# A change to a kernel

A Trainium2 kernel in raw Bass. Each change is traced through the code before it is run; then its result is given, and at the end why.

## The inputs

From the reference program:

~~~python
D_MODEL = 1024
BATCH = 1
SEQ = 512
DEPTH = 4
CTX_LEN = 256
GRID_W = 64
N_MIXERS = 3
EPS = 1e-6
GDN_HEAD_DIM = 128
GDN_QK_HEADS = D_MODEL // GDN_HEAD_DIM
GDN_V_HEADS = 2 * GDN_QK_HEADS
GDN_KEY_DIM = GDN_QK_HEADS * GDN_HEAD_DIM
GDN_VAL_DIM = GDN_V_HEADS * GDN_HEAD_DIM
GDN_CONV_DIM = 2 * GDN_KEY_DIM + GDN_VAL_DIM
GDN_IN_DIM = GDN_CONV_DIM + GDN_VAL_DIM + 4 * GDN_V_HEADS
GDN_CONV_WIDTH = 4
GDN_CHUNK = 64
LRU_WIDTH = D_MODEL
LRU_BLOCKS = 8
LRU_BLOCK = LRU_WIDTH // LRU_BLOCKS
LRU_CONV_WIDTH = 4
LRU_C = 8.0
ATT_HEAD_DIM = 64
ATT_Q_HEADS = D_MODEL // ATT_HEAD_DIM
ATT_KV_HEADS = ATT_Q_HEADS // 4
ATT_GROUP = ATT_Q_HEADS // ATT_KV_HEADS
ATT_Q_DIM = ATT_Q_HEADS * ATT_HEAD_DIM
ATT_KV_DIM = ATT_KV_HEADS * ATT_HEAD_DIM
ATT_IN_DIM = 2 * ATT_Q_DIM + 2 * ATT_KV_DIM
ATT_WINDOW = 128
ATT_BLOCK = 128
ROPE_BASE = 10000.0
N_GDN_LAYERS = (DEPTH + 2) // 3
N_LRU_LAYERS = (DEPTH + 1) // 3
N_ATT_LAYERS = DEPTH // 3
~~~

The reference program's inputs, by name, type and shape:

~~~text
x: float32 [1, 512, 1024]
c: float32 [1, 1024]
ctx: float32 [1, 256, 1024]
c_ctx: float32 [1024]
ada_w: float32 [4, 1024, 3072]
ada_b: float32 [4, 3072]
norm_pre: float32 [4, 1024]
norm_post: float32 [4, 1024]
gdn_w_in: float32 [2, 1024, 6208]
gdn_conv_w: float32 [2, 4, 4096]
gdn_a_log: float32 [2, 2, 16]
gdn_dt_bias: float32 [2, 2, 16]
gdn_g_norm: float32 [2, 128]
gdn_w_out: float32 [2, 2048, 1024]
lru_w_in: float32 [1, 1024, 2048]
lru_conv_w: float32 [1, 4, 1024]
lru_conv_b: float32 [1, 1024]
lru_w_ra: float32 [1, 2, 8, 128, 128]
lru_b_ra: float32 [1, 2, 1024]
lru_w_ri: float32 [1, 2, 8, 128, 128]
lru_b_ri: float32 [1, 2, 1024]
lru_lam: float32 [1, 2, 1024]
lru_w_out: float32 [1, 1024, 1024]
att_w_in: float32 [1, 1024, 2560]
att_sinks: float32 [1, 16]
att_w_out: float32 [1, 1024, 1024]
~~~

## The kernel

This version passes the check below. Parts that the changes do not touch are left out, as marked.

~~~python
from contextlib import ExitStack
import numpy as np
import concourse.bass as bass
from concourse import mybir
F32 = mybir.dt.float32
U32 = mybir.dt.uint32
BF16 = mybir.dt.bfloat16
ACT = mybir.ActivationFunctionType
ALU = mybir.AluOpType
AX = mybir.AxisListType
ds = bass.ds
D = 1024
# ... lines 13 to 15 left out
T = CTX + SEQ
NT = T // P
CT = CTX // P
DEPTH = 4
# ... lines 20 to 25 left out
AKV, AGRP, AHD, WIN = 4, 4, 64, 128
# ... lines 27 to 70 left out
    def at(self, h, k=None):
# ... lines 72 to 176 left out
def start_phase(env):
# ... lines 178 to 190 left out
    def sync(sp):
# ... lines 192 to 196 left out
        for name, blk, row, n in loads:
            src = flat_dram(a[name]).rearrange("(r q) -> r q", q=P)
            for i in range(0, n, P):
                m = min(P, n - i)
                sp.dma_start(v.rows[row:row + m, blk + i // P, :], src[i:i + m, :]).then_inc(loaded.sem, 16)
# ... lines 202 to 204 left out
    def vector(dve):
        dve.memset(v.rows, 0.0).then_inc(cleared.sem, 1)
# ... lines 207 to 218 left out
    def tensor(pe):
        pe.wait_ge(loaded.sem, loaded.at(0))
        for b in range(5):
            mm = pe.transpose(env.ps[:, b // 4, (b % 4) * P:(b % 4 + 1) * P], v.rows[:, b, :], env.ident)
# ... lines 223 to 239 left out
ADA_ARENA = [("w", (ADA_CHUNKS, KD, 512)), ("cc", (KD, 32)), ("part", (2, 512)), ("sel", (2,)), ("rows", (5, P)), ("junk", (2, D))]
# ... lines 241 to 406 left out
class ModRows:
# ... lines 408 to 419 left out
    def load_cond(self, sp):
        for s, name in enumerate(("c", "c_ctx")):
            sp.dma_start(self.cond[:, s], flat_dram(self.env.a[name]).partition_broadcast(P)).then_inc(*self.cond_ld.up(s))
    def load(self, eng, m):
        if m >= ADA_TILES:
            return
        i = m % len(self.tiles)
        eng.wait_ge(self.summed.sem, self.summed.at(m - len(self.tiles), 1))
        eng.dma_start(self.tiles[i], self.env.a["ada_t"][self.layer - ADA_LAYERS, m * P:(m + 1) * P]).then_inc(*self.tile_ld[i].up(m))
# ... lines 429 to 442 left out
    def add_up(self, act, m, s):
        act.wait_ge(self.product_done.sem, self.product_done.at(m, s))
        act.activation(self.term(m, s), self.term(m, s), ACT.Copy,
                       accum_out=self.env.mod[:, self.layer, m, s:s + 1]).then_inc(*self.summed.up(m, s))
# ... lines 447 to 467 left out
    plan, done, uses, before, last_in = {}, {}, [], {}, {}
# ... lines 469 to 494 left out
        at = 0
# ... lines 496 to 514 left out
        spent, goal, at = 0.0, 0.0, 0
# ... lines 516 to 529 left out
def gdn_phase(env, l, j):
# ... lines 531 to 546 left out
    plan, done, uses, before = fill_plan(last)
# ... lines 548 to 556 left out
    t_mm = seq("t_mm", [(k,) for k in ("rows", "turn", "total")])
# ... lines 558 to 655 left out
    def sync(sp):
# ... lines 657 to 685 left out
        for d in BOTH:
            sp.dma_start(a["sums"][d], R2[32 * d:32 * d + 16]).then_inc(*t_row.up(d, 0))
            sp.dma_start(a["rows"][d], R5[32 * d:32 * d + 16]).then_inc(*t_row.up(d, 1))
        sp.wait_ge(t_row.sem, t_row.at(1, 1))
        load_g(0)
        for n in SLOTS:
            m = n + 1
            if 0 <= m < GU:
                sp.wait_ge(ro.sem, ro.at(m - 2, NT - 1, 1))
                sp.wait_ge(qdd.sem, qdd.at(m - 1, 1))
                for d in BOTH:
                    sp.dma_start(flat(QD[m % 2][d]), a["rows"][d, m].partition_broadcast(P)).then_inc(*eg.up(m, d))
# ... lines 698 to 725 left out
    def tensor(pe):
# ... lines 727 to 742 left out
        def fill(n, use, i, steps):
# ... lines 744 to 749 left out
            if use[0] in "XVZ":
                slot = "XVZ".index(use[0])
# ... lines 752 to 890 left out
        project(pe, env, 4, (0, 1)).then_inc(*t_mm.up("rows"))
# ... lines 892 to 908 left out
    def scalar(act):
# ... lines 910 to 1042 left out
        for n in SLOTS:
            m = n + 1
            for p in range(POS):
# ... lines 1046 to 1055 left out
                elif n > -2 and p in EXP_AT and n + 2 in U:
                    decay(n + 2, EXP_AT.index(p))
# ... lines 1058 to 1068 left out
    def vector(dve):
# ... lines 1070 to 1105 left out
        dve.wait_ge(t_mm.sem, t_mm.at("rows"))
# ... lines 1107 to 1115 left out
        dve.tensor_tensor(R0, R0, R1, ALU.add).then_inc(*t_dve.up("sp"))
        dve.wait_ge(t_dve.sem, t_dve.at("sp"))
# ... lines 1118 to 1306 left out
def lru_phase(env, l):
# ... lines 1308 to 1537 left out
    def vector(dve):
# ... lines 1539 to 1580 left out
                dve.wait_ge(pa.sem, pa.at(n - 1, 2))
            else:
                dve.wait_ge(pad.sem, pad.at(0, 1))
            dve.wait_ge(gd.sem, gd.at(n - 2, 3))
            dve.wait_ge(iu.sem, iu.at(n - 2, 1, 1))
            dve.tensor_scalar(acc, src[:, 0:CONVW], convt[:, 0, n:n + 1], env.vec[:, 0, CB_ROW + n:CB_ROW + n + 1],
                              ALU.mult, ALU.add).then_inc(*cv.up(n, 0))
            for w in range(1, 4):
                dve.wait_ge(cv.sem, cv.at(n, w - 1))
                dve.scalar_tensor_tensor(acc, src[:, w:w + CONVW], convt[:, w, n:n + 1], acc,
                                         ALU.mult, ALU.add).then_inc(*cv.up(n, w))
        def recur(n):
            A, B = v.a[n % 2], v.t[n % 2]
            for d in range(2):
                dve.wait_ge(ex.sem, ex.at(n, d))
                dve.wait_ge(sq.sem, sq.at(n, d))
                dve.scalar_tensor_tensor(B[:, d], A[:, d], 1.0, B[:, d], ALU.add, ALU.mult).then_inc(*bd.up(n, d, 0))
                dve.wait_ge(bd.sem, bd.at(n, d, 0))
                dve.wait_ge(iu.sem, iu.at(n, d, 1))
                dve.tensor_tensor(B[:, d], B[:, d], v.i[n % 2][:, d], ALU.mult).then_inc(*bd.up(n, d, 1))
            dve.wait_ge(bd.sem, bd.at(n, 1, 1))
            dve.tensor_tensor_scan(v.h0, A[:, 0], B[:, 0], 0.0, ALU.mult, ALU.add).then_inc(*scn.up(n, 0))
            rev = lambda x, t0, t1: x[:, t0:t1][:, ::-1]
            dve.tensor_tensor_scan(rev(v.h1, 0, CTX), rev(A[:, 1], 0, CTX), rev(B[:, 1], 0, CTX), 0.0,
                                   ALU.mult, ALU.add).then_inc(*scn.up(n, 1))
            dve.wait_ge(scn.sem, scn.at(n, 1))
            dve.tensor_tensor_scan(rev(v.h1, CTX, T), rev(A[:, 1], CTX, T), rev(B[:, 1], CTX, T),
                                   v.h1[:, 0:1], ALU.mult, ALU.add).then_inc(*scn.up(n, 2))
            dve.wait_ge(scn.sem, scn.at(n, 2))
            dve.wait_ge(st.sem, st.at(n - 2))
            dve.tensor_tensor(v.gt[n % 2], v.h0, v.h1, ALU.add).then_inc(*og.up(n, 0))
            dve.wait_ge(og.sem, og.at(n, 0))
            dve.wait_ge(sgd.sem, sgd.at(n))
            dve.tensor_tensor(v.gt[n % 2], v.gt[n % 2], v.sg[n % 2], ALU.mult).then_inc(*og.up(n, 1))
        def add(n, which):
            dve.wait_ge(pk.sem, pk.at(n, {2: 2, 7: 5, 4: 4}[which]))
            if which == 2:
                for to, of in pieces(H0):
                    ins = dve.tensor_tensor(v.pad[(n + 1) % 2][:, to], v.pad[(n + 1) % 2][:, to], v.first[:, of], ALU.add)
            else:
                to = v.sg[n % 2][:, H1 if which == 7 else H0]
                ins = dve.tensor_tensor(to, to, v.kw if which == 7 else v.ku, ALU.add)
            ins.then_inc(*pa.up(n, which))
        def add_up(n):
            (ua, ub), (za, zb) = ((t[:, 0:KD2], t[:, KD2:]) for t in (w_u(n + 1), env.W[:, 2 + n % 2]))
            dve.wait_ge(wz[n % 2].sem, wz[n % 2].at(n))
            dve.wait_ge(pd.sem, pd.at(n - 2, 3))
            dve.tensor_tensor(sum_of(n, 1), za, zb, ALU.add).then_inc(*sums.up(n, 1))
            dve.wait_ge(wu[(n + 1) % 2].sem, wu[(n + 1) % 2].at(n + 1))
            dve.wait_ge(sums.sem, sums.at(n, 1))
            dve.tensor_tensor(sum_of(n, 2), sum_of(n, 1), ua, ALU.subtract).then_inc(*sums.up(n, 2))
            dve.tensor_tensor(za, ua, za, ALU.subtract).then_inc(*sums.up(n, 3))
            dve.wait_ge(sums.sem, sums.at(n, 2))
            dve.tensor_tensor(sum_of(n, 4), ub, sum_of(n, 2), ALU.subtract).then_inc(*sums.up(n, 4))
        add_up(0)
        conv_u(0)
        for n in range(LRU_N + 1):
            if n in JOINT:
                add(n, 2)
            if n + 1 in JOINT:
                add_up(n + 1)
            if n:
                recur(n - 1)
            if n in JOINT:
                add(n, 7)
                add(n, 4)
                conv_u(n + 1)
    def gpsimd(pool):
        pool.tensor_tensor(h1, env.hT[:, 0:KD2, H1], env.hT[:, 0:KD2, H0], ALU.subtract).then_inc(*h1form.up(1))
        for n in N:
            for d in range(2):
                pool.wait_ge(sig.sem, sig.at(n, 2 * d + 1, 1))
                for i, (t0, t1) in enumerate(PARTS):
                    x = v.i[n % 2][:, d, t0:t1]
                    pool.tensor_tensor(x, x, u_part(n, i), ALU.mult).then_inc(*iu.up(n, d, i))
    return dict(sync=sync, tensor=tensor, scalar=scalar, vector=vector, gpsimd=gpsimd)
ATT_STEP = 2 * NT
ATT_COST = {"0": (1,) * 8, "1": (2,) * 8, "kd0": (1,), "kd1": (2,), "kp": (2,), "vt": (0.26,) * 6, "qp0": (2,), "qp1": (2,)}
ATT_USES = ("KV0", "KV1", "Q00", "kd0", "Q01", "kd1", "kp", "vt", "Q10", "qp0", "Q11", "Z00", "qp1", "Z01", "Z10", "Z11")
ATT_THIRDS = (5, 3, 3)
# ... lines 1661 to 1669 stand in the diff
        uses = [(w - 1 if use[:2] == "Z1" else w, use) for use in ATT_USES]
        uses = [(g, use) for g, use in uses if 0 <= g < AKV]
        order += uses
        steps = [(g, use, i, c) for g, use in uses for i, c in enumerate(ATT_COST.get(use, ATT_COST.get(use[-1])))]
        last = {use: max(i for _, u, i, c in steps if u == use) for g, use in uses}
        slots = range(ATT_STEP * (w - 1), ATT_STEP * w) if w < AKV else range(ATT_STEP * (w - 1), ATT_Z_LAST + 1)
        each = sum(step[3] for step in steps) / len(slots)
        spent, goal, at = 0.0, 0.0, 0
        for p in slots:
            for third in range(3):
                goal += each * ATT_THIRDS[third] / sum(ATT_THIRDS)
                here = []
                while at < len(steps) and (spent < goal - 1e-6 or (p == slots[-1] and third == 2)):
                    g, use, i, c = steps[at]
                    here.append((g, use, i, i == last[use]))
                    spent += c
                    at += 1
                plan[p, third] = here
                done[p, third] = [(gg, use) for gg, use, i, end in here if end]
        assert at == len(steps)
    return plan, done, order
def att_phase(env, l):
    a = env.a
    j = 0
    SC = AHD ** -0.5
    both = [("q", (2, T)), ("k", (T,)), ("sz", (2, T)), ("gt", (2, T)), ("vt", (NT, AHD))]
    v = carve(env, [(name + "1", shape) for name, shape in both] + [
                    ("rot", (SEQ,)), ("sk", (16,)), ("mx", (2, 4)), ("nm", (2, 4)), ("se", (2, 4)), ("es", (2, 4)),
                    ("sums", (2, 4)), ("rec", (2, 4)), ("s", (4, 640), 2), ("pt", (5, 512), 2), ("bandb", (2, P)),
                    ("dup", (2, AHD)), ("pdup", (2, AHD)), ("rot", (SEQ,)), ("kv", (T,))] + [(name + "0", shape) for name, shape in both] +
              [("cond", (2, D)), ("wt", (D,), 3), ("prod", (D,), 1)])
    v.update({name: [v[name + "0"], v[name + "1"]] for name, _ in both})
    ow, ogated = out_blocks(env)
    out_ld = [Seq(env, f"out_ld{k}", [("w",), ("g",)], 16) for k in range(KD)]
    env.out_ready = out_ready = [(sig, sig.at("g")) for sig in out_ld]
    env.out_ld = out_ld
    w_out = a["att_w_out"][j].rearrange("(k p) n -> p k n", p=P)
    plan, done, order = att_plan()
    seq = lambda name, keys, step=1: Seq(env, "att_" + name, keys, step)
    G = range(AKV)
    TILES = range(AKV * NT)
    PAIRS = range(AKV * ATT_STEP)
    SLOTS = range(-ATT_STEP, AKV * ATT_STEP + 4)
    on_dve = ("kd1", "kp", "qp0", "qp1")
    before = {key: order[i - 2] if i >= 2 else (-1, order[i][1]) for i, key in enumerate(order)}
    def window(t):
        if t < CT:
            return None
        return max(t - 1, CT), min(t + 1, NT - 1)
    def blocks(t):
        w = window(t)
        return list(range(CT)) + (list(range(w[0], w[1] + 1)) if w else [])
    blocks_of = [(n, i) for n in TILES for i in range(len(blocks(n % NT)))]
    skl = seq("sink_ld", [("all",)], 16)
    rows = ModRows(env, DEPTH - 1, v.cond, v.wt, v.prod)
    cst = seq("cst", [(k,) for k in ("band", "dup0", "dup1", "pdup0", "pdup1")])
    wkv = Seq(env, "gdn_w_v", [(g, i) for g in G for i in range(2)], 16)
    wq = Seq(env, "gdn_w_x", [(g, u) for g in G for u in range(2)], 16)
    wz = [seq("w_z", [(g,) for g in G], 16), Seq(env, "gdn_w_z", [(g,) for g in G], 16)]
    st = Seq(env, "gdn_st", [(g,) for g in G], 16)
    ad = Seq(env, "gdn_fill_done", order)
    aev = Seq(env, "gdn_fill_kept", [key for key in order if key[1] not in on_dve])
    dev = seq("fill_dve", [key for key in order if key[1] in on_dve])
    cosd = seq("cos", [(g, u) for g in G for u in range(2)])
    rad = seq("rope", [(g, k) for g in G for k in ("k", 0, 1)])
    szd = Seq(env, "lru_silu_z", [(g,) for g in G])
    sc = seq("scores", [(p, i) for p in PAIRS for i in range(2)])
    mxd = seq("max", [(p, i) for p in PAIRS for i in range(2)])
    nmd = seq("negmax", [(p, i) for p in PAIRS for i in range(2)])
    ex = seq("exp", [(p, i) for p in PAIRS for i in range(2)])
    sed = seq("sink_arg", [(n,) for n in TILES])
    esd = seq("sink_exp", [(n,) for n in TILES])
    den = seq("den", [(n, k) for n in TILES for k in ("sum", "rec")])
    nrm = seq("prob", [(n, r) for n in TILES for r in range(AGRP)])
    tp = seq("turn", blocks_of)
    te = seq("turned", blocks_of)
    pv = seq("values", [(n,) for n in TILES])
    og = seq("gated", [(n,) for n in TILES])
    gm = Seq(env, "gdn_og", [(g,) for g in G])
    QC, KC, VC, ZC = 0, 1024, 1280, 1536
    def pair_cols(w, i):
        return env.ps[:, 2 * i:2 * i + 2, :].rearrange("p a b -> p (a b)")[:, 0:w]
    def fill_bank(use):
        return 6 + ATT_USES.index(use) % 2
    def turns_at(p, part):
        n = (p - 2) // 2
        if not 0 <= n < AKV * NT:
            return []
        i = part if p % 2 == 0 else 2 + part
        if p % 2 == 0 and part == 2:
            return []
        return [(n, i)] if i < len(blocks(n % NT)) else []
    def evict_source(use):
        b = fill_bank(use)
        return env.ps[:, b, 0:CTX] if use[-1] == "0" and use[0] in "KQZk" else env.ps[:, b, 0:SEQ]
    def lanes(use):
        return slice(0, CTX) if use[-1] == "0" else slice(CTX, T)
    first_kv = flat(v.s[0])[:, 0:D].rearrange("p (k n) -> p k n", k=KD)
    def load_first(sp):
        wk = a["att_w_in"][j].rearrange("(k p) n -> p k n", p=P)
        sp.dma_start(first_kv[:, :, 0:AHD], wk[:, :, KC:KC + AHD]).then_inc(*wkv.up(0, 0))
        sp.dma_start(first_kv[:, :, AHD:P], wk[:, :, VC:VC + AHD]).then_inc(*wkv.up(0, 1))
    env.lead[l] = (load_first, first_kv, wkv.sem, wkv.at(0, 1), fill_bank("KV1"))
    def sync(sp):
        wk = a["att_w_in"][j].rearrange("(k p) n -> p k n", p=P)
        def load_z(g, u):
            c = ZC + (2 * g + u) * P
            sp.dma_start(env.W[:, 3 + u], wk[:, :, c:c + P]).then_inc(*wz[u].up(g))
        def load_w(k):
            sp.dma_start(ow(k), w_out[:, k]).then_inc(*out_ld[k].up("w"))
        def load_out(k):
            load_w(k)
            sp.dma_start(ogated(k), a["scratch"][k]).then_inc(*out_ld[k].up("g"))
        def store(g):
            sp.wait_ge(gm.sem, gm.at(g))
            sp.wait_ge(st.sem, st.at(g - 1))
            sp.dma_start(a["scratch"][2 * g:2 * g + 2].rearrange("u p t -> p u t"), v.gt[g % 2]).then_inc(*st.up(g))
        def load(g, kind):
            if kind == "KV":
                sp.dma_start(env.W[:, 0, :, 0:AHD], wk[:, :, KC + g * AHD:KC + (g + 1) * AHD]).then_inc(*wkv.up(g, 0))
                sp.dma_start(env.W[:, 0, :, AHD:P], wk[:, :, VC + g * AHD:VC + (g + 1) * AHD]).then_inc(*wkv.up(g, 1))
            for u in range(2):
                if kind == "Q":
                    c = QC + (2 * g + u) * P
                    sp.dma_start(env.W[:, 1 + u], wk[:, :, c:c + P]).then_inc(*wq.up(g, u))
# ... lines 1795 to 1809 stand in the diff
                store(g - 2)
            if g >= 1:
                sp.wait_ge(ad.sem, ad.at(g - 1, "Z11"))
                load_z(g, 1)
        sp.wait_ge(rows.summed.sem, rows.summed.at(ADA_TILES - 1, 1))
        sp.wait_ge(st.sem, st.at(AKV - 3))
        for k in range(3):
            load_out(k)
        store(AKV - 2)
        sp.wait_ge(st.sem, st.at(AKV - 2))
        sp.wait_ge(pv.sem, pv.at(NT * (AKV - 1) - 1))
        sp.wait_ge(sc.sem, sc.at(ATT_STEP * (AKV - 1) - 1, 1))
        sp.wait_ge(rad.sem, rad.at(AKV - 1, 1))
        sp.wait_ge(ad.sem, ad.at(AKV - 1, "vt"))
        for k in range(3, ATT_AHEAD):
            load_out(k)
        load_w(ATT_AHEAD)
        sp.wait_ge(og.sem, og.at(NT * AKV - 1))
        store(AKV - 1)
        sp.wait_ge(st.sem, st.at(AKV - 1))
    def tensor(pe):
        ps = env.ps
        pe.wait_ge(cst.sem, cst.at("pdup1"))
        def fill(g, use, i, end):
            b = fill_bank(use)
            if i == 0:
                prev = before[g, use]
                sig = dev if prev[1] in on_dve else aev
                pe.wait_ge(sig.sem, sig.at(*prev))
            if use[0] in "KQZ":
                slot = 0 if use[0] == "K" else (1 if use[0] == "Q" else 3) + int(use[1])
                if i == 0 and use[-1] == "0":
                    if use[0] == "Z":
                        pe.wait_ge(wz[int(use[1])].sem, wz[int(use[1])].at(g))
                    else:
                        sig = wkv if use[0] == "K" else wq
                        pe.wait_ge(sig.sem, sig.at(g, 1))
                t0, t1 = PARTS[int(use[-1])]
                if (g, use) == (0, "KV1") and i < KD - 1:
                    return
                w = first_kv if (g, slot) == (0, 0) else env.W[:, slot]
                mm = pe.matmul(ps[:, b, 0:t1 - t0], w[:, i, :], env.hT[:, i, t0:t1], start=(i == 0), stop=(i == KD - 1))
            elif use == "vt":
                mm = pe.transpose(ps[:, b, i * AHD:(i + 1) * AHD], v.kv[AHD:P, i * P:(i + 1) * P], env.ident[AHD:P, AHD:P])
            elif use[0] == "k":
                pe.wait_ge(aev.sem, aev.at(g, "KV1"))
                src = v.kv[0:AHD, lanes(use)]
                mm = pe.matmul(ps[:, b, 0:CTX if use == "kd0" else SEQ], flat(v.pdup if use == "kp" else v.dup)[0:AHD], src,
                               start=True, stop=True)
            else:
                u = int(use[2])
                pe.wait_ge(aev.sem, aev.at(g, f"Q{u}1"))
                mm = pe.matmul(ps[:, b, 0:SEQ], env.perm, v.q[g % 2][:, u, CTX:T], start=True, stop=True)
            if end:
                mm.then_inc(*ad.up(g, use))
        def scores(p):
            g, t, pair = p // ATT_STEP, p % ATT_STEP // 2, p % 2
            if p % ATT_STEP == 0:
                pe.wait_ge(rad.sem, rad.at(g, 1))
                pe.wait_ge(aev.sem, aev.at(g, "Q11"))
            pe.wait_ge(ex.sem, ex.at(p - 1, 1))
            w = len(blocks(t)) * P
            segs = [(0, 0, CTX)]
            if window(t):
                lo, hi = window(t)
                segs.append((CTX, lo * P, (hi + 1 - lo) * P))
            edges = [(at, e) for at, e, there in ((CTX, 0, w > CTX and lo < t), (w - P, 1, w > CTX and hi > t)) if there]
            pieces = [(x, k0 + x - x0, min(x0 + n, 512 if x < 512 else 1024) - x) for x0, k0, n in segs
                      for x in ([x0] if x0 + n <= 512 else [x0, 512])]
            for x, k, m in pieces:
                for i in range(2):
                    rows = slice(i * AHD, (i + 1) * AHD)
                    mm = pe.matmul(ps[:, 2 * i + x // 512, x % 512:x % 512 + m], v.q[g % 2][rows, pair, t * P:(t + 1) * P],
                                   v.k[g % 2][rows, k:k + m], start=True, stop=True)
                    if x + m == w and not edges:
                        mm.then_inc(*sc.up(p, i))
            for i in range(2):
                for at, edge in edges:
                    mm = pe.matmul(ps[:, 2 * i + at // 512, at % 512:at % 512 + P], env.identb[:], v.bandb[:, edge],
                                   start=False, stop=True, skip_group_check=True)
                if edges:
                    mm.then_inc(*sc.up(p, i))
        def turn(n, i):
            at = blocks_of.index((n, i))
            if i == 0:
                pe.wait_ge(nrm.sem, nrm.at(n, AGRP - 1))
            if at >= 1:
                pe.wait_ge(te.sem, te.at(*blocks_of[at - 1]))
            for r in range(AGRP):
                o = (r % 2) * 256 + (r // 2) * P
                mm = pe.transpose(ps[:, 4, o:o + P], v.s[n % 2][:, r, i * P:(i + 1) * P], env.ident)
            mm.then_inc(*tp.up(n, i))
        def values(n):
            bl = blocks(n % NT)
            pe.wait_ge(te.sem, te.at(n, len(bl) - 1))
            pe.wait_ge(aev.sem, aev.at(n // NT, "vt"))
            pe.wait_ge(og.sem, og.at(n - 1))
            for i, kt in enumerate(bl):
                for half in range(2):
                    mm = pe.matmul(ps[half * AHD:(half + 1) * AHD, 5, 0:256], v.vt[n // NT % 2][:, kt, :],
                                   v.pt[n % 2][:, i, half * 256:(half + 1) * 256], start=(i == 0), stop=(i == len(bl) - 1))
            mm.then_inc(*pv.up(n))
        def forward(lo, hi):
            for at in range(lo, hi):
                k, i = at // 2, at % 2
                if at == 0:
                    pe.wait_ge(aev.sem, aev.at(AKV - 1, "Z11"))
                pe.wait_ge(out_ready[k][0].sem, out_ready[k][1])
                pe.matmul(ps[:, 6 + i, :], ogated(k)[:, CT * P:(CT + 1) * P], ow(k)[:, i * 512:(i + 1) * 512], start=(k == 0), stop=False)
        given = 0
        for p in SLOTS:
            if p in PAIRS:
                scores(p)
            if p % 2 == 0 and 0 <= (p - 4) // 2 < AKV * NT:
                values((p - 4) // 2)
            for third in range(3):
                for use in plan.get((p, third), []):
                    fill(*use)
                if third == 0:
                    forward(given, given + ATT_OUT.get(p, 0))
                    given += ATT_OUT.get(p, 0)
                for n, i in turns_at(p, third):
                    turn(n, i)
        assert given == 2 * ATT_AHEAD
    def scalar(act):
        ps = env.ps
        def keep(g, use):
            act.wait_ge(ad.sem, ad.at(g, use))
            src = evict_source(use)
            if use[0] == "K":
                act.wait_ge(ad.sem, ad.at(g - 1, "vt"))
                act.copy(v.kv[:, lanes(use)], src).then_inc(*aev.up(g, use))
            elif use[0] == "Q":
                act.wait_ge(sc.sem, sc.at(ATT_STEP * (g - 1) - 1, 1))
                act.activation(v.q[g % 2][:, int(use[1]), lanes(use)], src, ACT.Copy, scale=SC).then_inc(*aev.up(g, use))
            elif use == "kd0":
                act.wait_ge(sc.sem, sc.at(ATT_STEP * (g - 1) - 1, 1))
                act.copy(v.k[g % 2][:, 0:CTX], src).then_inc(*aev.up(g, use))
            elif use == "vt":
                act.wait_ge(pv.sem, pv.at(NT * (g - 1) - 1))
                act.copy(v.vt[g % 2], ps[:, fill_bank(use), 0:NT * AHD].rearrange("p (t e) -> p t e", t=NT)).then_inc(*aev.up(g, use))
            else:
                act.wait_ge(gm.sem, gm.at(g - 2))
                act.copy(v.sz[g % 2][:, int(use[1]), lanes(use)], src).then_inc(*aev.up(g, use))
        def exps(p):
            g, t, pair = p // ATT_STEP, p % ATT_STEP // 2, p % 2
            n = p // 2
            w = len(blocks(t)) * P
            for i in range(2):
                r = 2 * pair + i
                act.wait_ge(nmd.sem, nmd.at(p, i))
                if r == 0:
                    act.wait_ge(tp.sem, tp.at(n - 2, len(blocks((n - 2) % NT)) - 1))
                    act.wait_ge(den.sem, den.at(n - 2, "rec"))
                act.activation(v.s[n % 2][:, r, 0:w], pair_cols(w, i), ACT.Exp, bias=v.nm[:, n % 2, r:r + 1],
                               accum_out=v.sums[:, n % 2, r:r + 1]).then_inc(*ex.up(p, i))
            if pair == 1:
# ... lines 1967 to 1982 stand in the diff
                for n, i in turns_at(p, third):
                    act.wait_ge(tp.sem, tp.at(n, i))
                    act.wait_ge(pv.sem, pv.at(n - 2))
                    act.copy(v.pt[n % 2][:, i], ps[:, 4, :]).then_inc(*te.up(n, i))
            if p in (ATT_STEP - 1, 2 * ATT_STEP - 1, 3 * ATT_STEP - 1, ATT_Z_LAST):
                g = p // ATT_STEP
                act.wait_ge(aev.sem, aev.at(g, "Z11"))
                act.activation(v.sz[g % 2], v.sz[g % 2], ACT.Silu).then_inc(*szd.up(g))
    def vector(dve):
        ps = env.ps
        dve.tensor_copy(v.bandb, env.band.rearrange("p (a b) -> p a b", a=3)[:, 0:3:2]).then_inc(*cst.up("band"))
        for u in range(2):
            dve.tensor_copy(v.dup[0:AHD, u], env.ident[0:AHD, 0:AHD]).then_inc(*cst.up(f"dup{u}"))
        for u in range(2):
            dve.tensor_copy(v.pdup[0:AHD, u], env.perm[0:AHD, 0:AHD]).then_inc(*cst.up(f"pdup{u}"))
        dve.wait_ge(skl.sem, skl.at("all"))
        def rope(g, use):
            dve.wait_ge(ad.sem, ad.at(g, use))
            src = evict_source(use)
            if use == "kd1":
                dve.wait_ge(sc.sem, sc.at(ATT_STEP * (g - 1) - 1, 1))
                dve.tensor_tensor(v.k[g % 2][:, CTX:T], src, env.cos, ALU.mult).then_inc(*dev.up(g, use))
            else:
                last_add = {"kp": (g - 1, 1), "qp0": (g, "k"), "qp1": (g, 0)}[use]
                dve.wait_ge(rad.sem, rad.at(*last_add))
                dve.tensor_tensor(v.rot, src, env.sin, ALU.mult).then_inc(*dev.up(g, use))
        def maxima(p):
            g, t, pair = p // ATT_STEP, p % ATT_STEP // 2, p % 2
            n = p // 2
            w = len(blocks(t)) * P
            for i in range(2):
                r = 2 * pair + i
                dve.wait_ge(sc.sem, sc.at(p, i))
                if r == 0:
                    dve.wait_ge(esd.sem, esd.at(n - 2))
                dve.tensor_reduce(v.mx[:, n % 2, r:r + 1], pair_cols(w, i), AX.X, ALU.max).then_inc(*mxd.up(p, i))
                dve.wait_ge(mxd.sem, mxd.at(p, i))
                dve.tensor_scalar(v.nm[:, n % 2, r:r + 1], v.mx[:, n % 2, r:r + 1], v.sk[:, 4 * g + r:4 * g + r + 1], -1.0,
                                  ALU.max, ALU.mult).then_inc(*nmd.up(p, i))
            if pair == 1:
                dve.wait_ge(nmd.sem, nmd.at(p, 1))
                dve.tensor_tensor(v.se[:, n % 2], v.sk[:, 4 * g:4 * g + 4], v.nm[:, n % 2], ALU.add).then_inc(*sed.up(n))
        def normalise(n):
            w = len(blocks(n % NT)) * P
            dve.wait_ge(esd.sem, esd.at(n))
            dve.tensor_tensor(v.rec[:, n % 2], v.sums[:, n % 2], v.es[:, n % 2], ALU.add).then_inc(*den.up(n, "sum"))
            dve.wait_ge(den.sem, den.at(n, "sum"))
            dve.reciprocal(v.rec[:, n % 2], v.rec[:, n % 2]).then_inc(*den.up(n, "rec"))
            dve.wait_ge(den.sem, den.at(n, "rec"))
            for r in range(AGRP):
                s = v.s[n % 2][:, r, 0:w]
                dve.tensor_scalar(s, s, v.rec[:, n % 2, r:r + 1], None, ALU.mult).then_inc(*nrm.up(n, r))
        def gate(n):
            g, t = n // NT, n % NT
            c = slice(t * P, (t + 1) * P)
            dve.wait_ge(pv.sem, pv.at(n))
            if t == 0:
                dve.wait_ge(st.sem, st.at(g - 2))
            if g < AKV - 1 or t == 0:
                dve.tensor_copy(v.gt[g % 2][:, :, c], ps[:, 5, 0:256].rearrange("p (i n) -> p i n", i=2)).then_inc(*og.up(n))
                return
            if t == 1:
                dve.wait_ge(szd.sem, szd.at(g))
            dve.tensor_tensor(v.gt[g % 2][:, :, c], ps[:, 5, 0:256].rearrange("p (i n) -> p i n", i=2),
                              v.sz[g % 2][:, :, c], ALU.mult).then_inc(*og.up(n))
        for p in SLOTS:
            if p == MOD_SLOT:
                rows.finish(dve)
            if p in PAIRS:
                maxima(p)
            if p % 2 == 0 and 0 <= (p - 4) // 2 < AKV * NT:
                gate((p - 4) // 2)
            if p % 2 and p in PAIRS:
                normalise(p // 2)
            for third in range(3):
                for g, use in done.get((p, third), []):
                    if use in on_dve:
                        rope(g, use)
    def gpsimd(pool):
        def gate(g):
            c = slice(0, P if g == AKV - 1 else T)
            pool.wait_ge(szd.sem, szd.at(g))
            pool.wait_ge(og.sem, og.at(NT * g + (0 if g == AKV - 1 else NT - 1)))
# ... lines 2066 to 2072 stand in the diff
            pool.wait_ge(dev.sem, dev.at(g, "kp"))
            pool.tensor_tensor(k, k, v.rot, ALU.add).then_inc(*rad.up(g, "k"))
            for u in range(2):
                for m in ((at + 2,), (at + 3, at + 4))[u]:
                    rows.multiply(pool, m)
                q = v.q[g % 2][:, u, CTX:T]
                pool.wait_ge(ad.sem, ad.at(g, f"qp{u}"))
                pool.tensor_tensor(q, q, env.cos, ALU.mult).then_inc(*cosd.up(g, u))
# ... lines 2081 to 2087 stand in the diff
        gate(AKV - 1)
    return dict(sync=sync, tensor=tensor, scalar=scalar, vector=vector, gpsimd=gpsimd)
OUT_AHEAD = 2
LRU_AHEAD = 6
TAIL_K, TAIL_LEFT, TAIL_SUM = 15, 40, 48
OUT_TURN = {(2, 3): 0, (3, 1): 1, (3, 3): 2, (4, 2): 3, (5, 2): 4}
TAIL_TURN = {(4, 1): 2, (4, 3): 3, (5, 2): 4}
TAIL_TURN_AT = {5: 0, 8: 1}
OUT_ORDER = ("Y0", "Y1", "X0", "X1", "E0", "Y2", "E1", "X2", "E2", "Y3", "X3", "E3", "Y4", "X4", "E4", "Y5", "X5", "E5")
TAIL_ORDER = ("Y0", "Y1", "X0", "X1", "E0", "E1", "Y2", "X2", "Y3", "X3", "E2", "E3", "Y4", "X4", "E4", "Y5", "X5", "E5")
def out_blocks(env):
    at = lambda k: env.arena_w // 8 * 8 - (k + 1) * (D + T)
    return (lambda k: env.arena[:, at(k):at(k) + D]), (lambda k: env.arena[:, at(k) + D:at(k) + D + T])
def out_phase(env, l):
    a = env.a
    name = ("gdn", "lru", "att", "gdn")[l]
    KC = 16 if name == "gdn" else 8
    w_out = a[name + "_w_out"][l // 3].rearrange("(k p) n -> p k n", p=P)
    last = l == DEPTH - 1
    tiles = list(range(CT, NT)) + ([] if last else list(range(CT)))
    TN = range(len(tiles))
    ready = env.out_ready if name != "gdn" else None
    ahead = {"gdn": TAIL_K, "lru": LRU_AHEAD, "att": ATT_AHEAD}[name]
    ks = list(range(ahead, KC)) + list(range(ahead))
    joint = name == "gdn"
    order = [(s[0], int(s[1])) for s in (TAIL_ORDER if joint else OUT_ORDER) if int(s[1]) < len(tiles) and not (last and s[0] != "Y")]
    turn = {} if last else TAIL_TURN if joint else OUT_TURN
    if ready:
        w_at, g_at = out_blocks(env)
    else:
        v = carve(env, [("g", (KC, T)), ("w", (KC, D))])
        place = {KC - 1: KC - 1, 0: KC - 2}
        w_at, g_at = (lambda k: v.w[:, place.get(k, k - 1)]), (lambda k: v.g[:, k])
    wf = env.W[:].rearrange("p a b c -> p (a b c)")
    gb = wf[:, 0:2 * D].rearrange("p (s n) -> p s n", s=2)
    dg = wf[:, 2 * D:3 * D].rearrange("p (i n) -> p i n", i=2)
    yt, junk, xn = (wf[:, i * D:(i + 1) * D] for i in (3, 4, 5))
    seq = lambda name, keys, step=1: Seq(env, "out_" + name, keys, step)
    per = lambda m: [(n, i) for n in TN for i in range(m)]
    ld = [] if ready else [seq(f"ld{k}", [("w",), ("g",)], 16) for k in range(KC)]
    there = ready or [(sig, sig.at("g")) for sig in ld]
    def tail_load(sp):
        for k in (KC - 1, 0):
            sp.dma_start(w_at(k), w_out[:, k]).then_inc(*ld[k].up("w"))
    env.tail_load[l] = tail_load
    dgd = seq("diag", [(n, i) for n in range(4) for i in range(4)])
    gbm = seq("gain_mm", [(n,) for n in range(4)])
    gbe = seq("gain", [(n,) for n in range(4)])
    mmd = seq("mm", per(2))
    ysq = seq("y_square", per(2))
    yvar = seq("y_var", per(2))
    ystd = seq("y_std", per(1))
    yrs = seq("y_rstd", per(1))
    ym = seq("y_scaled", per(2))
    xad = seq("x_added", per(1))
    xsq = seq("x_square", per(0 if last else 1))
    xvar = seq("x_var", per(0 if last else 1))
    xstd = seq("x_std", per(0 if last else 1))
    xrs = seq("x_rstd", per(0 if last else 1))
    xnd = seq("x_norm", per(0 if last else 1))
    trd = seq("turned", per(0 if last else 1))
    hta = seq("h_act", per(0 if last else 4))
    htd = seq("h_dve", per(0 if last else 4))
    stored = seq("stored", per(1) if last else [], 16)
    def sync(sp):
        g0 = CTX if last else 0
        if name == "att":
            sp.dma_start(g_at(ATT_AHEAD), a["scratch"][ATT_AHEAD]).then_inc(*env.out_ld[ATT_AHEAD].up("g"))
            for k in range(ATT_AHEAD + 1, KC):
                sp.dma_start(w_at(k), w_out[:, k]).then_inc(*env.out_ld[k].up("w"))
                sp.dma_start(g_at(k), a["scratch"][k]).then_inc(*env.out_ld[k].up("g"))
        for k in [] if ready else ks:
            if k not in (0, KC - 1):
                sp.dma_start(w_at(k), w_out[:, k]).then_inc(*ld[k].up("w"))
            sp.dma_start(g_at(k)[:, g0:T], a["scratch"][k][:, g0:T]).then_inc(*ld[k].up("g"))
        if not last:
            env.lead[l + 1][0](sp)
        if last:
            for n, t in enumerate(tiles):
                sp.wait_ge(xad.sem, xad.at(n, 0))
# ... lines 2168 to 2323 left out
def kernel(**inputs):
# ... lines 2325 to 2329 left out
    for name in _INS:
        arrays[f"in_{name}"] = np.ascontiguousarray(inputs[name][:ADA_LAYERS] if name == "ada_w" else inputs[name])
        aps[name] = nc.dram_tensor(f"in_{name}", arrays[f"in_{name}"].shape, F32, kind="ExternalInput").ap()
    for name, arr, dt in (("cst", cst, F32), ("mask", mask, U32)):
        arrays[f"in_{name}"] = arr
        aps[name] = nc.dram_tensor(f"in_{name}", arr.shape, dt, kind="ExternalInput").ap()
    arrays["in_ada_t"] = np.ascontiguousarray(inputs["ada_w"][ADA_LAYERS:].transpose(0, 2, 1))
    aps["ada_t"] = nc.dram_tensor("in_ada_t", (DEPTH - ADA_LAYERS, 3 * D, D), F32, kind="ExternalInput").ap()
    aps["rows"] = nc.dram_tensor("decay_rows", (2, 16, T), F32).ap()
    aps["sums"] = nc.dram_tensor("decay_sums", (2, 16, T), F32).ap()
    aps["scratch"] = nc.dram_tensor("gated", (16, P, T), F32).ap()
    aps["out"] = nc.dram_tensor("out_0", (1, SEQ, D), F32, kind="ExternalOutput").ap()
    build(nc, aps)
    return _run(nc, [arrays], core_ids=[0]).results[0]["out_0"]
~~~

## The check

Each version is built for the chip and then run in the instruction-level simulator with its race detector on. The run must end, and the outputs must be finite and agree with the reference within bounds. A version can fail by a data race, a semaphore race, a deadlock, NaN or inf, wrong values, a read of memory that it has not written, or a refusal by the build. The simulator fills memory that was never written with NaN and refuses most reads of bytes that still belong to an earlier tile. The race detector takes semaphore waits and drains, with what follows from them, as order. Queue order serves between TensorE's matmuls and transposes, except in the row-tile case below; on another engine it does not order a compute instruction's write after an earlier compute instruction's read, whatever the distance. It also counts as data races, when nothing orders them, two engines on one PSUM bank and 32-partition quadrant, reads included; two matmuls from different row tiles of one tiling mode into one bank and quadrant; and two Pool instructions in which different Q7 cores both read or both write the same 16 partitions, the cores being counted from each operand's start partition. A wait on an engine's compute instruction covers its earlier compute instructions. Most reads of SBUF or PSUM bytes last written under another tensor's name are refused, padding included.

## Change 1, to the kernel above

~~~diff
--- before.py
+++ after.py
@@ -1661,9 +1661,8 @@
 ATT_Z_LAST = 41
 ATT_OUT = {42: 1, 43: 1, 44: 1, 45: 1, 46: 1, 47: 1, 48: 3, 49: 1, 50: 1, 51: 1}
 ATT_AHEAD = 6
-MOD_AT = (-5, -3, -2, -1, 1, 2, 3, 4, 5, 6, 7, 8, 10, 11, 13, 14, 15, 16, 17, 18, 19, 20, 22, 23)
-MOD_SILU = -9
-MOD_SLOT = 26
+MOD_AT = (*range(1, 12), *range(13, 24), 25, 26)
+MOD_SLOT = 28
 def att_plan():
     plan, done, order = {}, {}, []
     for w in range(AKV + 1):
@@ -1795,15 +1794,16 @@
         load(0, "Q")
         load_z(0, 0)
         load_z(0, 1)
-        rows.load_cond(sp)
-        for m in range(3):
-            rows.load(sp, m)
         sp.dma_start(v.sk, flat_dram(a["att_sinks"][j]).partition_broadcast(P)).then_inc(*skl.up("all"))
         for g in G:
             if g + 1 < AKV:
                 for kind, use in (("KV", "KV1"), ("Q", "Q11")):
                     sp.wait_ge(ad.sem, ad.at(g, use))
                     load(g + 1, kind)
+            if g == 0:
+                rows.load_cond(sp)
+                for m in range(3):
+                    rows.load(sp, m)
                 sp.wait_ge(ad.sem, ad.at(g, "Z01"))
                 load_z(g + 1, 0)
             if g >= 2:
@@ -1967,16 +1967,16 @@
                 act.wait_ge(sed.sem, sed.at(n))
                 act.activation(v.es[:, n % 2], v.se[:, n % 2], ACT.Exp).then_inc(*esd.up(n))
         for p in SLOTS:
+            if p in MOD_AT:
+                for s in range(2):
+                    rows.add_up(act, MOD_AT.index(p), s)
             if p in PAIRS:
                 exps(p)
-            if p == MOD_SILU:
+            if p in MOD_AT:
+                rows.load(act, MOD_AT.index(p) + 3)
+            if p == 0:
                 rows.silu(act)
             for third in range(3):
-                if third == 0 and p - 1 in MOD_AT:
-                    rows.load(act, MOD_AT.index(p - 1) + 3)
-                if third == 1 and p in MOD_AT:
-                    for s in range(2):
-                        rows.add_up(act, MOD_AT.index(p), s)
                 for g, use in done.get((p, third), []):
                     if use not in on_dve:
                         keep(g, use)
@@ -2066,7 +2066,7 @@
             gt = v.gt[g % 2][:, :, c]
             pool.tensor_tensor(gt, gt, v.sz[g % 2][:, :, c], ALU.mult).then_inc(*gm.up(g))
         for g in G:
-            at = 10 * g - 4
+            at = 11 * g - 8
             for m in (at, at + 1):
                 rows.multiply(pool, m)
             k = v.k[g % 2][:, CTX:T]
@@ -2081,7 +2081,7 @@
                 pool.wait_ge(dev.sem, dev.at(g, f"qp{u}"))
                 pool.wait_ge(cosd.sem, cosd.at(g, u))
                 pool.tensor_tensor(q, q, v.rot, ALU.add).then_inc(*rad.up(g, u))
-            for m in range(at + 5, at + 10):
+            for m in range(at + 5, at + 11):
                 rows.multiply(pool, m)
             if g >= 1:
                 gate(g - 1)
~~~

### Trace

1. The diff, in order.
- Hunk 1: `MOD_AT` becomes `(*range(1, 12), *range(13, 24), 25, 26)`, `MOD_SILU` goes, and `MOD_SLOT` moves from 26 to 28.
- Hunk 2: in `sync`, `load_cond` and the first three `rows.load` calls leave the head and enter the `for g in G` loop under a new `if g == 0:`. Buffers: `v.cond`, `v.wt`; the neighbours are `load_z` and `wz[0]`.
- Hunk 3: in `scalar`, `add_up` moves to the start of a slot, `load` to just after `exps`, and `silu` to p == 0.
- Hunks 4 and 5: in `gpsimd`, `at = 11 * g - 8`, and the last range runs to `at + 11`.

2. Hunk 1: does `MOD_AT` cover every tile? The three parts give 11 + 11 + 2 = 24 entries. The old tuple also had 24, and 3*D rows in tiles of 128 make 24. Index 0 is p = 1, index 10 is p = 11, index 11 is p = 13, index 21 is p = 23, and indices 22 and 23 are p = 25 and 26. `rows.finish(dve)` at p = 28 follows the last sum in slot numbering. The counts agree.

3. Hunks 4 and 5: does the Pool form each product once and in order? For g = 0, `at` = -8, so the calls are m = -8, -7, then -6, then -5, -4, then -3..2. For g = 1, `at` = 3 gives 3, 4, 5, 6, 7, 8..13. For g = 2 it is 14..24, and for g = 3, 25..35. Every m of 0..23 appears once, in order. The old code also called `multiply` outside 0..23 (-4 at the start, 35 at the end), but the guard in `multiply` is in lines left out.

4. Hunk 3: can ScalarE stall on a product that itself needs a later ScalarE instruction? NT = 6, so ATT_STEP = 12. For g = 0, the Pool reaches m = 0 after `rad.up(0, 1)`. `silu` at p = 0 follows `exps(0)`, which needs `scores(0)` and through it `rad.at(0, 1)`. That precedes m = 0 on the Pool, so no cycle arises there. `add_up(0)` is at p = 1.

5. The middle trip, g = 1, slots 0..11. The costs sum to 130.56, or 10.88 per slot. `kp` ends at 53, which is slot 4 (43.5 to 54.4). `qp0` ends at 64.56, slot 5. `qp1` ends at 90.56, slot 8. Product m = 5 follows the `kp` add and is summed at p = 6; m = 6 follows the `qp0` add and is summed at p = 7; m = 8 follows the `qp1` add and is summed at p = 9. Each sum comes in a slot after the fill it depends on. Tile m + 3 is loaded right after sum m, so `load(act, 13)` is at p = 11 and m = 13 is summed at p = 14. No cycle shows here.

6. Hunk 2, the copies themselves. At g = 0 SP waits `ad.at(0, "KV1")` and `ad.at(0, "Q11")`, issues the group-1 K, V and Q loads, then `load_cond` and tiles 0..2. These destinations are written later than before, and by the same SP queue. The wait for `Q11` does not depend on `silu` or on any product, since `Q11` is filled in slots below 0. The moved copies close.

7. Hunk 2, the block structure. Which block do the two context lines after the insertion belong to?
Before, the body read:
`if g + 1 < AKV:` at 12 spaces, the `for kind, use in ...` loop at 16, then `sp.wait_ge(ad.sem, ad.at(g, "Z01"))` and `load_z(g + 1, 0)` at 16. Both were thus in the `g + 1 < AKV` block and ran for g = 0, 1, 2.
The new line `if g == 0:` stands at 12 spaces, the level of `if g + 1 < AKV:`. It ends that block. `rows.load_cond(sp)` and the `for m` loop stand at 16, and the two unchanged lines at 16 now follow inside `if g == 0:`.

8. Running the new loop:
- g = 0: KV and Q of group 1, cond, tiles, wait for Z01 of group 0, `load_z(1, 0)`.
- g = 1: KV and Q of group 2. `if g == 0` is false, so there is no `load_z(2, 0)`. `if g >= 1` waits for `ad.at(0, "Z11")` and runs `load_z(1, 1)`.
- g = 2: KV and Q of group 3, no `load_z(3, 0)`, then `store(0)` and `load_z(2, 1)`.
- g = 3: `store(1)`, `load_z(3, 1)`.
With the head's `load_z(0, 0)` and `load_z(0, 1)`, `wz[1]` receives its four increments of 16. `wz[0]` receives only two, for groups 0 and 1: 32 in all.

9. Who waits on `wz[0]`? In `fill`, for `Z00` and `Z10` the test is `use[-1] == "0"`, and the line is `pe.wait_ge(wz[int(use[1])].sem, wz[int(use[1])].at(g))`. `use[1]` is "0" for `Z00`. For g = 2, `at(2)` is the value after the third of `[(g,) for g in G]` at step 16, which is 48 above the base. The semaphore stops at 32 above it.
Could another source supply the missing 16? `wz[0]` is `seq("w_z", ...)`, named "att_w_z". Its only printed `up` is in `load_z`, and the only printed calls with u = 0 are the two counted. The body of `Seq` is left out, but its use everywhere is up per key and wait per key.

10. Where it stops: `Z00` of g = 2 is filled in window w = 2, slots 12..23. `Z00` begins after cost 80.56, about slot 19. TensorE stops there for good. `scores(20)` and later never issue, so `sc`, `nmd`, `ex` and `ad` for `Z00` of group 2 stay low. ScalarE, VectorE and the Pool then wait on them, and SP waits at g = 3 for `ad.at(2, "Z11")`. Nothing outside this ring can raise `wz[0]`, since SP has no u = 0 load left in its program. The stale group-1 weights in `env.W[:, 3]` are therefore never multiplied as group 2, so wrong values do not come first.

11. Does something else fail before slot 19? `cond` and `wt` are written later than before by the same issuer. The sums and products keep their waits on `summed` and `product_done`, whose `multiply` body is left out. No printed line shows an unordered pair.

12. Weighing: the missing `load_z(2, 0)` and `load_z(3, 0)` are certain on every schedule, because the wait for 48 has only 32 to meet it. The other rearrangements trace cleanly on the printed lines. The forecast is a hang in the attention phase, with TensorE waiting on "att_w_z" for group 2.

Verdict before the run: it deadlocks (chance of passing: 3 in 100).

### Result

The version deadlocked.

~~~text
DeadlockException: Deadlock detected!
simulate(): machine quiescent with 41 timeline(s) still parked — deadlock:
  core 0 I-12211: parked on SemWait { wait: SyncWait { sync_type: semaphore, id: 237, ant_name: Some("att_w_z"), wait_mode: sem_ge_imm, wait_value: Some(64), wait_reg: None }, receive_overhead_ns: 29 }
  core 0 I-25873: parked on SemWait { wait: SyncWait { sync_type: semaphore, id: 248, ant_name: Some("att_turn"), wait_mode: sem_ge_imm, wait_value: Some(30), wait_reg: None }, receive_overhead_ns: 4 }
  core 0 I-32980: parked on SemWait { wait: SyncWait { sync_type: semaphore, id: 240, ant_name: Some("att_scores"), wait_mode: sem_ge_imm, wait_value: Some(42), wait_reg: None }, receive_overhead_ns: 11 }
  core 0 I-37592: parked on SemWait { wait: SyncWait { sync_type: semaphore, id
~~~

## Trying a fix

Steps 7 to 9 found it. The parked "att_w_z" wait of 64 is `wz[0].at(2)`: 48 above a base that is likely 16. "att_turn" 30 and "att_scores" 42 fit the slot 19 stall with likely bases of 1. The message is cut after that.

~~~diff
--- before.py
+++ after.py
@@ -1801,8 +1801,8 @@
                     sp.wait_ge(ad.sem, ad.at(g, use))
                     load(g + 1, kind)
-            if g == 0:
-                rows.load_cond(sp)
-                for m in range(3):
-                    rows.load(sp, m)
+                if g == 0:
+                    rows.load_cond(sp)
+                    for m in range(3):
+                        rows.load(sp, m)
                 sp.wait_ge(ad.sem, ad.at(g, "Z01"))
                 load_z(g + 1, 0)
~~~

Nested one level deeper, the new block no longer ends `if g + 1 < AKV:`, so `load_z(g + 1, 0)` runs for g = 0, 1, 2 and `wz[0]` gets four increments. The moved loads keep their place. The hang hid slots from 19 on: the Pool forms m = 23 only after sum 22 at p = 25 if `prod` is the only buffer, and `scores(24)` needs nothing later than m = 21. No ring shows; left-out bodies leave some risk. Chance of passing: 87 in 100.

The patched version passed the check.

The run confirms that `load_z(g + 1, 0)` belongs to `if g + 1 < AKV:` and that the check finds no fault past slot 19; it was not run on a chip. The patch cures the fault and gives up no part of the change. The starts of 16 and 1 rest on the left-out `Seq`, and that every product goes through the one `prod` buffer rests on the left-out `term` and `multiply`; neither is proven.

## Why change 1 failed

A wait for a count ends only if the program issues that many increments; if too few are issued, no schedule can end it. This follows from how a semaphore wait works. Before the change, `load_z(g + 1, 0)` sat under `if g + 1 < AKV:`, so each later group had its load.

By the code a chip would hang too: no instruction supplies the missing increments. The Trainium skill's page "Debugging Trainium Hangs" lists unsatisfiable semaphore waits among kernel-level causes.

The trace in hindsight. The decisive steps were 7 to 9.

Step 5 is false in "m = 13 is summed at p = 14". `MOD_AT` index 11 is 13, 12 is 14 and 13 is 15, so it is p = 15.

Step 10 is false in "SP waits at g = 3 for `ad.at(2, "Z11")`". SP stops earlier, at g = 2, on `ad.at(g - 1, "Z11")`: `att_plan` puts `Z11` of group 1 in window 2, after `Z00` of group 2. The step's list of low semaphores also misses `tp`, on which ScalarE waits, and the Pool waits for `ad.at(2, "qp1")`, a fill that comes after `Z00`.

Step 3 leaned on the left-out `multiply` guard and step 9 on the left-out `Seq`. The passing run of the patched version bears out step 12's view that the other rearrangements hold in this check.

To carry over. When a block is inserted into an indented loop body, reread which `if` the unchanged lines after it now belong to, and recount the increments that the waits on the semaphores they raise need.
